# A change to a kernel

A Trainium2 kernel in raw Bass. Each change is traced through the code before it is run; then its result is given, and at the end why.

## The inputs

From the reference program:

~~~python
D_MODEL = 1024
BATCH = 1
SEQ = 256
DEPTH = 1
MEM_LEN = 256
MLA_NOPE = 128
MLA_ROPE = 64
MLA_V = 128
MLA_HEADS = D_MODEL // MLA_V
MLA_KV_RANK = 256
GLA_HEADS = 4
GLA_DK = D_MODEL // 2 // GLA_HEADS
GLA_DV = D_MODEL // GLA_HEADS
GLA_GATE_RANK = 16
GLA_GATE_NORMALIZER = 16.0
GLA_CHUNK = 64
MEM_HEADS = 4
MEM_DQK = 64
MEM_DV = D_MODEL // MEM_HEADS
N_BRANCHES = 3
D_FF = 4 * D_MODEL
ATTN_BLOCK = 128
ROPE_THETA = 10000.0
EPS = 1e-6
IN_SPLITS = (
    MLA_HEADS * (MLA_NOPE + MLA_ROPE),
    MLA_KV_RANK,
    MLA_ROPE,
    GLA_HEADS * GLA_DK,
    GLA_HEADS * GLA_DK,
    GLA_HEADS * GLA_DV,
    GLA_GATE_RANK,
    GLA_HEADS * GLA_DV,
    MEM_HEADS * MEM_DQK,
    N_BRANCHES * D_MODEL,
)
D_IN = sum(IN_SPLITS)
GRID_W = 64
CTX_LEN = 256
HEAD_DIM = 64
A_HEADS = 8
A_KV_HEADS = 2
A_GROUPS = A_HEADS // A_KV_HEADS
B_HEADS = 8
B_KV_HEADS = 2
B_GROUPS = B_HEADS // B_KV_HEADS
WINDOW = 128
BLOCK = 128
D_FF_2 = 2816
CONV_WIDTH = 3
LN_EPS = 1e-5
N_MOD = 6
def setup_inputs(seed=0):
    out = dict(first_inputs(seed))
    for name, value in second_inputs(seed + 1).items():
        if name != "x":
            out[name + "_2"] = value
    return out
def setup_inputs(seed=0):
    import zlib
    import numpy as np
    out = dict(_drawn_inputs(seed))
    spreads = {}
    factors = {'g_mix': 4.041,
     'b_gate': 8.0,
     'g_ckv': 8.0,
     'g_q_nope': 8.0,
     'g_k_nope': 8.0,
     'g_q_rope': 8.0,
     'g_k_rope': 8.0,
     'b_gla_gate': 8.0,
     'g_gla_out': 8.0,
     'g_mem': 8.0,
     'g_q_mem': 8.0,
     'g_k_mem': 8.0,
     'g_ffn': 3.334,
     'ctx_2': 8.0,
     'c_ctx_2': 6.141,
     'b_mod_2': 5.738,
     'b_in_2': 8.0,
     'attn_sink_2': 8.0,
     'q_norm_g_2': 8.0,
     'k_norm_g_2': 8.0,
     'w_branch_b_2': 2.958,
     'ln1_b_2': 2.876,
     'conv_b_2': 8.0,
     'ln2_b_2': 2.85}
    for name, (base, spread) in spreads.items():
        noise = np.random.default_rng([zlib.crc32(name.encode()), seed]).standard_normal(out[name].shape)
        drawn = base * np.exp(spread * noise) if base else spread * noise
        out[name] = jnp.asarray(drawn.astype(out[name].dtype))
    for name, factor in factors.items():
        out[name] = (out[name] * factor).astype(out[name].dtype)
    return out
~~~

## The kernel

This version passes the check below. Parts that the changes do not touch are left out, as marked.

~~~python
from contextlib import ExitStack
import numpy as np
import concourse.bass as bass
import concourse.mybir as mybir
F32 = mybir.dt.float32
F32R = mybir.dt.float32r
I32 = mybir.dt.int32
I8 = mybir.dt.int8
ALU = mybir.AluOpType
ACT = mybir.ActivationFunctionType
AX = mybir.AxisListType
P = 128
D = 1024
SEQ = 256
T = SEQ // P
KT = D // P
NEG = -1e30
EPS = 1e-6
H_MLA, NOPE, ROPE, V_MLA, KV_RANK = 8, 128, 64, 128, 256
H_GLA, DK_GLA, DV_GLA, GATE_RANK = 4, 128, 256, 16
# ... lines 21 to 35 left out
UNIT = 2
COLS = 512
AHEAD = 3
class Order:
    def __init__(self, eng, sem):
        self.eng, self.sem, self.n, self.i, self.per = eng, sem, 0, None, 0
    def done(self, ins):
        self.n += 1
        ins.then_inc(self.sem, 1)
        self.eng.wait_ge(self.sem, self.n if self.i is None else self.n + self.per * self.i)
# ... lines 46 to 51 left out
def panels():
    out = [(f"MK{c}", KT, 1) for c in range(3)]
    out += [("AQ", KT, 2)]
    out += [(n, KT, 1) for n in ("CK", "GQ", "GK", "V0", "V1", "R0", "R1", "Q0", "Q1", "Q2", "G20", "G21")]
    out += [(f"UKV{c}", KV_RANK // P, 1) for c in range(4)]
    out += [(f"G{b}{c}", KT, 1) for b in (1, 0) for c in range(2)]
    out += [("WO0", KT, 1), ("WO1", KT, 1), ("CX", KT, 2)]
    out += [(f"WU{c}", KT, 1) for c in range(D_FF // COLS)]
    out += [("WD0", D_FF // P, 1), ("WD1", D_FF // P, 1)]
    out += [(f"IN{c}", KT, 1) for c in range(7)]
    out += [("BA0", KT // 2, 1), ("BA1", KT // 2, 1), ("BB0", KT // 2, 1), ("BB1", KT // 2, 1)]
    out += [("OUT0", KT, 1), ("OUT1", KT, 1)]
    out += [(f"UP{c}", KT, 2) for c in range(FF2 // (COLS // 2))]
# ... lines 65 to 67 left out
class Plan:
    def __init__(self):
        self.no, self.unit, self.landed, self.cols = {}, {}, [], []
        loads = [0] * RING
        for i, (name, kts, per_unit) in enumerate(panels()):
            self.no[name], self.unit[name] = i, len(self.landed)
            for u in range(len(self.landed), len(self.landed) + kts // UNIT):
# ... lines 75 to 80 left out
PLAN = Plan()
def uses(names, banks=2):
    return {n: (i % banks, i // banks) for i, n in enumerate(names)}
def t_names():
    g = lambda n, k: [f"{n}.{i}" for i in range(k)]
# ... lines 86 to 94 stand in the diff
    out += ["modt.10", "mod.11"] + g("kB", 2) + ["modt.11"] + g("qB", 2)
    out += attention_t("AB", 2 * HEADS * T)
    out += g("oab", 4) + g("ym", 4) + g("gate1", 2) + g("x3", 4)
# ... lines 98 to 100 left out
def attention_t(name, n, extra=()):
    out = []
    for i in range(n + 1):
        if i < n:
            out.append(f"{name}.PT{i}")
        if i >= 1:
            out.append(f"{name}.O{i - 1}")
        out += extra[i:i + 1]
    return out
T_USE = uses(t_names())
S_USE = uses([f"MEM.{i}" for i in range(H_MEM)] + ["gla.0.0", "gla.0.1", "gla.off"]
             + [f"gla.{s}.{t}" for s in range(1, 8) for t in range(T)]
             + [f"MLA.{i}" for i in range(H_MLA)] + [f"AB.{i}" for i in range(2 * HEADS * T)])
LT_ORDER = ["me", "h", "y", "hc", "h2", "x2", "oab", "ym", "x3"]
def hybrid_kernel(nc, a, out):
    ctx = ExitStack()
    with ctx:
        def sem(name):
            return ctx.enter_context(nc.semaphore(name))
        def sb(name, shape, dt=F32, scope=ctx):
            return scope.enter_context(nc.sbuf_tensor(name, shape, dt))
# ... lines 122 to 124 left out
        raw = sb("raw", [P, RING, UNIT, COLS])
        whi = sb("whi", [P, RING, UNIT, COLS], F32R)
        wlo = sb("wlo", [P, RING, UNIT, COLS], F32R)
# ... lines 128 to 134 stand in the diff
        ccol = sb("ccol", [P, 4, 2 * FT2])
# ... lines 136 to 144 stand in the diff
        probT = sb("probT", [P, 2, COLS])
        work = sb("work", [P, T, D])
        stat = sb("stat", [P, 8, 16])
# ... lines 148 to 167 left out
        def ar(at, *shape):
            v = arena[:, at:at + int(np.prod(shape))]
            if len(shape) == 1:
                return v
            names = "abcd"[:len(shape)]
            return v.rearrange(f"p ({' '.join(names)}) -> p {' '.join(names)}", **dict(zip(names, shape)))
        o_mem = ar(0, T, D)
        r_gla = ar(2048, T, D)
        o_mla = ar(4096, T, D)
        gqT, gkT = ar(4096, H_GLA, SEQ), ar(5120, H_GLA, SEQ)
        mqT, mkT = ar(4096, 2, SEQ), ar(4608, 2, SEQ)
        decay = ar(6144, H_GLA, SEQ)
        eq, ek = ar(7168, 512), ar(7680, 512)
        rsig = ar(5120, T, COLS)
        angle, turns = ar(13312, T, 64), ar(13440, T, 64)
        q = ar(8192, T, 1536)
        kvm = ar(8192, T, 1280)
        kv = ar(11264, T, 2048)
        memx = ar(11264, T, D)
        attn = ar(11264, 3, H_GLA, P)
        og = ar(6144, T, H_GLA, DV_GLA)
        zb, ze = ar(11264, H_GLA, SEQ), ar(12288, H_GLA, SEQ)
        zflag = ar(13312, H_GLA * T, P)
        wg, aT = ar(14336, 512), ar(14848, SEQ)
        ck = ar(15360, T, 320)
        aq = ar(16000, T, 272)
        gv = ar(16544, T, D)
        gq, gk = ar(18592, T, 512), ar(19616, T, 512)
        gqd, gkd = ar(18592, H_GLA, SEQ), ar(19616, H_GLA, SEQ)
        qnT, knT = ar(15360, H_MLA, SEQ), ar(17408, H_MLA, SEQ)
        qrT, kpT = ar(19456, H_MLA // 2, SEQ), ar(20480, SEQ)
        kpe = work[:, 0, 512:768].rearrange("p (t c) -> p t c", t=T)
        room = ar(4096, T * H_MLA, NOPE)
        rope_sq = prob[:].rearrange("p a b -> p (a b)").rearrange("p (h c) -> p h c", c=ROPE)
        qh = ar(8192, T * H_MLA, NOPE + ROPE)
        kh = ar(11264, T * H_MLA, NOPE + V_MLA)[:, :, 0:NOPE]
        og_heads = ar(6144, T * H_GLA, DV_GLA)
        og_sq = probT[:].rearrange("p a b -> p (a b)").rearrange("p (h c) -> p h c", c=DV_GLA)
        vrow = [ar(4096 + 128 * i, 128) for i in range(3)]
        ltb = [sb(f"ltb_{n}", [P, KT, SEQ], F32R) for n in ("hi", "lo")]
# ... lines 208 to 212 left out
        three = ExitStack()
        qkv = sb("qkv", [P, T, 1536], F32, three)
        qT = [sb(f"qT_{b}", [P, HEADS // 2, SEQ], F32, three) for b in "ab"]
        kT = [sb(f"kT_{b}", [P, KVH, 2 * SEQ], F32, three) for b in "ab"]
# ... lines 217 to 226 stand in the diff
        conv = sb("conv", [P, 4, SEQ], F32, four)
        sig = sb("sig", [P, 2, SEQ], F32, four)
        tap = sb("tap", [P, 4, 4], F32, four)
        four.close()
        landed = [sem(f"weights_landed{i}") for i in range(RING)]
        hi_ready, split_ready, unit_used = sem("hi_ready"), sem("split_ready"), sem("unit_used")
        panel_out = [sem(f"panel_out{i}") for i in range(2)]
        t_full = [sem(f"turned_full{i}") for i in range(2)]
        t_free = [sem(f"turned_free{i}") for i in range(2)]
        s_full = [sem(f"scores_full{i}") for i in range(2)]
# ... lines 237 to 243 stand in the diff
        gate_in, gate_sig = sem("gate_in"), sem("gate_sigmoid")
        up_done, up_hi = sem("up_done"), sem("up_hi")
        conv_lin, conv_sig, conv_mul = sem("conv_lin"), sem("conv_sig"), sem("conv_mul")
        gla_exp, gla_in = sem("gla_exp"), sem("gla_in")
        act_order, dve_order, pool_order = sem("act_order"), sem("dve_order"), sem("pool_order")
        stored = sem("stored")
        once = {}
        def ev(name):
            if name not in once:
                once[name] = sem(name)
            return once[name]
        BIASED = ["G20", "G21", "G10", "G11", "G00", "G01", "CX"] + [f"IN{c}" for c in range(7)]
        STEPS = {"MEM": (0, H_MEM), "MLA": (H_MEM, H_MLA), "AB": (H_MEM + H_MLA, 2 * HEADS * T)}
# ... lines 257 to 260 left out
        def rows(w, k):
            return w[k * UNIT * P:(k + 1) * UNIT * P, :].rearrange("(k p) n -> p k n", p=P)
        def loads_of(name, k):
            w, w2 = a["w_in"], a["w_in_2"]
            kind, c = name.rstrip("0123456789"), int("".join(ch for ch in name if ch.isdigit()) or 0)
            if kind == "MK":
                first, n = [(0, 256), (256, COLS), (256 + COLS, COLS)][c]
                return [(0, rows(a["w_mem_kv"], k)[:, :, first:first + n])]
            if kind == "AQ":
                return [(0, rows(w, k)[:, :, COL["a"]:COL["a"] + GATE_RANK]),
                        (GATE_RANK, rows(w, k)[:, :, COL["qm"]:COL["qm"] + 256])]
            if kind == "CX":
                return [(0, rows(w2, k)[:, :, 512:768]), (256, rows(w2, k)[:, :, 1280:1536])]
            if kind == "CK":
                return [(0, rows(w, k)[:, :, COL["ck"]:COL["ck"] + 320])]
            if kind == "G":
                first = COL["gates"] + (c // 10) * D + (c % 10) * COLS
                return [(0, rows(w, k)[:, :, first:first + COLS])]
# ... lines 279 to 289 left out
        def _(sp):
            sp.dma_start(memx, a["mem"].rearrange("(t p) d -> p t d", p=P)).then_inc(ev("mem_landed"), 16)
            sp.dma_start(x[:], a["x"].rearrange("(t p) d -> p t d", p=P)).then_inc(ev("x_landed"), 16)
            def bias_load(name):
# ... lines 294 to 301 left out
                src = a["b_in_2"][int(name[2:]) * COLS:][:COLS] if name.startswith("IN") else \
                    a["b_gate"][int(name[1]) * D + int(name[2]) * COLS:][:COLS]
                sp.dma_start(bias[:, n % 2], src.partition_broadcast(P)).then_inc(bias_landed[n % 2], 16)
            def panel(name):
                for k in range(units_of(name)):
                    u = PLAN.unit[name] + k
                    if k == units_of(name) - 1 and name in n_gate:
                        bias_load(name)
                    sp.wait_ge(split_ready, u + 1)
                    if name.startswith("DN"):
                        for kk in range(UNIT):
                            r = (UNIT * k + kk) * P
                            sp.dma_start(raw[:, u % RING, kk], a["w_down_2"][r:r + P, COLS * int(name[2]):][:, 0:COLS])\
                              .then_inc(landed[u % RING], 16)
                        continue
                    for first, src in loads_of(name, k):
                        sp.dma_start(raw[:, u % RING, :, first:first + src.shape[2]], src)\
                          .then_inc(landed[u % RING], 16)
            for name in PLAN.no:
                if name.startswith("WU"):
                    if name == "WU0":
                        u0 = PLAN.unit[name]
                        with sp.Fori(0, D_FF // COLS) as c:
                            for k in range(KT // UNIT):
                                sp.wait_ge(split_ready, u0 + k + 1 + 4 * c)
                                sp.dma_start(raw[:, (u0 + k) % RING],
                                             rows(a["w_up"], k)[:, :, bass.ds(COLS * c, COLS)])\
                                  .then_inc(landed[(u0 + k) % RING], 16)
                elif name.startswith("UP"):
                    if name == "UP0":
                        u0 = PLAN.unit[name]
                        with sp.Fori(0, FF2 // 256) as c:
                            for k in range(KT // UNIT):
                                sp.wait_ge(split_ready, u0 + k + 1 + 4 * c)
                                for e in range(2):
                                    sp.dma_start(raw[:, (u0 + k) % RING, :, 256 * e:256 * e + 256],
                                                 rows(a["w_up_2"], k)[:, :, bass.ds(FF2 * e + 256 * c, 256)])\
                                      .then_inc(landed[(u0 + k) % RING], 16)
                else:
                    panel(name)
                if name == "G11":
                    b, k = T_USE["qr.1"]
                    sp.wait_ge(t_full[b], k + 1)
                    sp.dma_start(ar(8192, T, D), a["ctx_2"].rearrange("(t p) d -> p t d", p=P))\
                      .then_inc(ev("ctx_landed"), 16)
                if name == "OUT1":
                    b, k = T_USE["ym.3"]
                    sp.wait_ge(t_full[b], k + 1)
# ... lines 350 to 356 left out
                sp.wait_ge(ev("y_ready"), t + 1)
                sp.dma_start(out[t * P:(t + 1) * P, :], x[:, t, :]).then_inc(stored, 16)
            sp.wait_ge(stored, 16 * T)
# ... lines 360 to 366 stand in the diff
            pool.affine_select(out=ident[:], in_=ident[:], compare_op=ALU.not_equal, fill=1.0, base=0,
                               pattern=[[-1, P]], channel_multiplier=1).then_inc(ev("ident_ready"), 1)
            pool.affine_select(out=keep_past[:], in_=keep_past[:], compare_op=ALU.is_ge, fill=NEG, base=0,
# ... lines 370 to 376 stand in the diff
            for i in range(16):
                f = np.float32(10000.0) ** (-np.float32(i) / np.float32(16))
                ins = pool.memset(freq[:, 32 + i:64:16], float(np.float32(f)))
# ... lines 380 to 385 left out
            pool.sem_inc(ev("grid_ready"), 1)
# ... lines 387 to 393 left out
                if n < 6:
                    order.done(ins)
            ins.then_inc(ev("gmask_ready"), 1)
# ... lines 397 to 404 stand in the diff
            def unit(name, k, lhs, n=COLS, first_kt=None, i=None, per=0):
                u, (s, cnt) = PLAN.unit[name] + k, PLAN.bank(name)
                du, dc = (per * i, per // 8 * i) if i is not None else (0, 0)
                kt0 = UNIT * k if first_kt is None else first_kt
                last = k == units_of(name) - 1
                if k == 0:
                    pe.wait_ge(panel_out[s], cnt + 1 + dc)
                pe.wait_ge(split_ready, RING + u + 1 + du)
                for t in range(T):
                    for kk in range(UNIT):
                        tok = slice(t * P, (t + 1) * P)
                        pairs = [(1, whi), (0, whi), (0, wlo)]
                        for j, (part, w) in enumerate(pairs):
                            ins = pe.matmul(acc[s][:, t, 0:n], lhs[part][:, kt0 + kk, tok], w[:, u % RING, kk, 0:n],
                                            start=(k == 0 and kk == 0 and j == 0),
                                            stop=(last and kk == UNIT - 1 and j == 2))
                ins.then_inc(unit_used, 1)
            def panel(name, lhs, n=COLS, new=None):
                for k in range(units_of(name)):
                    if new:
                        lt_wait(new, k)
                    unit(name, k, lhs, n)
            def t_begin(name):
                b, k = T_USE[name]
                pe.wait_ge(t_free[b], k + 1)
                return tb[b], t_full[b]
            def turn_tokens(name, src, kts=KT, ready=None):
                for g in range(kts // 2):
# ... lines 433 to 435 left out
                    for kk in range(2):
                        for t in range(T):
                            c = P * (2 * g + kk)
                            ins = pe.transpose(bank[:, 256 * kk + P * t:256 * kk + P * t + P],
# ... lines 440 to 445 left out
            def attend(name, n, scores, blocks, values, fill_a=None, fill_b=None, after=None):
# ... lines 447 to 450 left out
                for i in range(n + 1):
# ... lines 452 to 465 left out
                    if i >= 1:
                        b, k = T_USE[f"{name}.PT{i - 1}"]
# ... lines 468 to 471 left out
                        after(i)
            def mod_panel(c):
# ... lines 474 to 485 stand in the diff
                b, k = T_USE[f"mod.{c}"]
                pe.wait_ge(t_free[b], k + 2)
                bank, full = t_begin(f"modt.{c}")
                for j in range(4):
                    ins = pe.transpose(bank[:, 2 * j:2 * j + 2], modrow[:, P * j:P * j + P], ident[0:2, 0:2])
                ins.then_inc(full, 1)
# ... lines 492 to 499 left out
            turn_tokens("me", work)
            panel("MK0", lta, 256, new="me")
            panel("MK1", lta)
            panel("MK2", lta)
            pe.wait_ge(ev("h_scaled"), T)
            turn_tokens("h", work)
            panel("AQ", lta, NARROW["AQ"], new="h")
            panel("CK", lta, NARROW["CK"])
# ... lines 508 to 513 left out
            panel("GQ", lta)
            b, k = T_USE["aT"]
# ... lines 516 to 558 left out
            for s in range(9):
# ... lines 560 to 580 left out
                elif s >= 2:
                    mod_turn(s // 2 - 1)
# ... lines 583 to 585 left out
            for t in range(T):
                for g in range(2):
                    bank, full = t_begin(f"go.{2 * t + g}")
# ... lines 589 to 595 left out
                    ins.then_inc(full, 1)
            pe.wait_ge(ev("ckT_ready"), 1)
            for c in range(4):
# ... lines 599 to 607 stand in the diff
                for j in range(2):
                    for t in range(T):
# ... lines 610 to 615 stand in the diff
                    for t in range(T):
                        ins = pe.transpose(bank[:, 256 * j + P * t:256 * j + P * t + P],
                                           work[:, t, 0:512][:, P * (2 * g + j):P * (2 * g + j) + P], ident[:])
# ... lines 619 to 628 left out
                        c = 256 * (2 * g + j)
                        ins = pe.transpose(bank[:, 256 * j + P * t:256 * j + P * t + P], kv[:, t, c:c + P], ident[:])
                ins.then_inc(full, 1)
# ... lines 632 to 638 stand in the diff
                    o = bank[:, P * t:P * t + P * (t + 1)]
                    pe.matmul(o, qnT[:, h, P * t:P * t + P], knT[:, h, 0:P * (t + 1)], start=True, stop=False)
                    ins = pe.matmul(o, qrT[lane, h // 2, P * t:P * t + P], kpT[lane, 0:P * (t + 1)],
                                    start=False, stop=True)
                return ins
            def mla_values(h, bank, pT):
                for t in range(T):
                    for kt in range(t + 1):
                        ins = pe.matmul(bank[:, P * t:P * t + P], pT[:, P * (t + kt):P * (t + kt) + P],
                                        kv[:, kt, 256 * h + P:256 * h + 2 * P], start=(kt == 0), stop=(kt == t))
                return ins
            attend("MLA", H_MLA, mla_scores, 3, mla_values, lambda i: fill(["G00", "G01"], i, 1))
            mod_panel(6)
            turn_tokens("y", r_gla, ready="branches_mixed")
            panel("WO0", lta, new="y")
            mod_turn(6)
            panel("WO1", lta)
            mod_panel(7)
            pe.wait_ge(ev("ctx_landed"), 16)
            turn_tokens("hc", ar(8192, T, D))
            mod_turn(7)
            panel("CX", lta, new="hc")
            pe.wait_ge(ev("h2_scaled"), T)
            turn_tokens("h2", work)
            def up_turn(c, i=None):
                pe.wait_ge(up_done, c + 1 + (2 * i if i is not None else 0))
                for g in range(2):
                    b, k = T_USE[f"WU{c}.{g}"]
                    pe.wait_ge(t_free[b], k + 1 + (2 * i if i is not None else 0))
                    for kk in range(2):
                        for t in range(T):
                            ins = pe.transpose(tb[b][:, 256 * kk + P * t:256 * kk + P * t + P],
                                               up[c % 2][:, t, P * (2 * g + kk):P * (2 * g + kk) + P], ident[:])
                    ins.then_inc(t_full[b], 1)
            panel("WU0", ltb, new="h2")
# ... lines 674 to 702 left out
            for br, (kn, qn) in enumerate((("kA", "qA"), ("kB", "qB"))):
# ... lines 704 to 723 left out
                if br == 0:
                    mod_turn(10)
                    mod_panel(11)
            for g in ("kA.0", "kA.1", "qA.0", "qA.1", "kB.0", "kB.1", "qB.0", "qB.1"):
                b, k = T_USE[g]
# ... lines 729 to 736 left out
            def ab_values(i, bank, pT):
                br, h, t = ab_step(i)
                for kt in range(4):
                    v = qkv[:, kt, 768 * br + 640:768 * br + 768] if kt < 2 else \
                        kvx[:, kt - 2, 256 * br + 128:256 * br + 256]
                    ins = pe.matmul(bank[:, 0:HD], pT[:, P * kt:P * kt + P], v[:, HD * (h // GROUP):][:, 0:HD],
                                    start=(kt == 0), stop=(kt == 3))
# ... lines 744 to 747 left out
            b, k = T_USE[f"AB.O{2 * HEADS * T - 1}"]
            pe.wait_ge(t_free[b], k + 2)
            b, k = T_USE[f"AB.O{2 * HEADS * T - 2}"]
# ... lines 751 to 758 left out
            turn_tokens("ym", ym, ready="ym_ready")
            panel("OUT0", lta, new="ym")
            panel("OUT1", lta)
# ... lines 762 to 767 stand in the diff
                    ins.then_inc(full, 1)
            gate_rows("gate1")
            pe.wait_ge(ev("x3_ready"), T)
            turn_tokens("x3", x)
            def conv_turn(c, i=None):
                s, k = PLAN.bank(f"UP{c}")
                pe.wait_ge(panel_out[s], k + 2 + (i if i is not None else 0))
                for g in range(2):
                    b, k = T_USE[f"UP{c}.{g}"]
                    pe.wait_ge(t_free[b], k + 1 + (2 * i if i is not None else 0))
                    for kk in range(2):
                        for t in range(T):
                            ins = pe.transpose(tb[b][:, 256 * kk + P * t:256 * kk + P * t + P],
                                               upv[c % 2][:, t, P * (2 * g + kk):P * (2 * g + kk) + P], ident[:])
                    ins.then_inc(t_full[b], 1)
            panel("UP0", ltb, new="x3")
# ... lines 784 to 789 left out
            for c in range(2):
                for k in range(FT2 // UNIT):
# ... lines 792 to 800 left out
        def _(act):
# ... lines 802 to 810 left out
            def ahead(pos):
                while cursor[0] < min(pos + AHEAD, PLAN.units):
                    split(cursor[0])
                    cursor[0] += 1
# ... lines 815 to 830 left out
            def t_out(name, dst, n=COLS, scale=1.0, parts=None):
                b, k = T_USE[name]
                act.wait_ge(t_full[b], k + 1)
                act.activation(dst, tb[b][0:(parts or P), 0:n], ACT.Copy, scale=scale).then_inc(t_free[b], 1)
            def attend(name, n, exps, at_scores, at_turn, blocks, after=None):
# ... lines 836 to 842 left out
                for i in range(n):
# ... lines 844 to 846 left out
                    if i >= 2:
                        b, k = T_USE[f"{name}.O{i - 2}"]
                        act.wait_ge(t_full[b], k + 1)
# ... lines 850 to 872 left out
            act.activation(sic[:], vcol[:, ROWS["c_2"][0]:ROWS["c_2"][0] + 16], ACT.Sigmoid).then_inc(ev("c_sig"), 1)
# ... lines 874 to 877 left out
            act.activation(rot[:, 0:2], rot[:, 0:2], ACT.Sin).then_inc(ev("rot_ready"), 1)
# ... lines 879 to 915 left out
            def gate(name):
                ahead(last_unit(name) + 1)
                act.wait_ge(gate_in, BIASED.index(name) + 1)
                p = acc[PLAN.bank(name)[0]]
                act.activation(p[:], p[:], ACT.Sigmoid).then_inc(gate_sig, 1)
            u0 = PLAN.unit["V1"]
            attend("MEM", H_MEM, mem_exps, lambda i: u0 + 4 * max(i - 1, 0), lambda i: u0 + 4 * i + 2, 4, mem_after)
            b, k = T_USE[f"MEM.O{H_MEM - 1}"]
            act.wait_ge(t_full[b], k + 1)
            evac("Q0", q[:, :, 0:COLS])
            for name, dst, f in (("gqT", gqT, DK_GLA ** -0.5), ("gkT", gkT, 1.0)):
# ... lines 927 to 929 left out
            for s in range(1, 9):
# ... lines 931 to 937 left out
                elif s in (6, 8):
                    gate(f"G2{s // 2 - 3}")
            for t in range(T):
                for g in range(2):
                    t_out(f"go.{2 * t + g}", og[:, t, 2 * g:2 * g + 2, :].rearrange("p a b -> p (a b)"))
# ... lines 943 to 949 left out
            b, k = T_USE["go.3"]
# ... lines 951 to 954 left out
                act.activation(og_sq[:, h % 4], og_heads[:, h], ACT.Square, accum_out=stat[:, 6, h:h + 1]).then_inc(ev("og_sum"), 1)
            ahead(PLAN.unit["G10"] + 3)
            act.wait_ge(ev("kk_free"), 1)
# ... lines 958 to 972 stand in the diff
                for t, (first, n) in enumerate(((0, P), (P, 2 * P))):
                    ins = act.activation(prob[:, slot, first:first + n], bank[:, first:first + n], ACT.Exp,
                                         bias=soft[:, slot, 2 + t:3 + t], scale=(NOPE + ROPE) ** -0.5,
# ... lines 976 to 983 stand in the diff
            ahead(PLAN.unit["CX"])
            for t in range(T):
# ... lines 986 to 990 left out
            lt_act("hc", lta)
            ahead(PLAN.unit["WU0"])
            lt_act("h2", ltb)
            def up_hi_of(c, i=None):
                d = 2 * i if i is not None else 0
                for g in range(2):
                    b, k = T_USE[f"WU{c}.{g}"]
                    act.wait_ge(t_full[b], k + 1 + d)
                    ft = 4 * c + 2 * g
                    dst = ff[0][:, ft:ft + 2, :] if i is None else ff[0][:, bass.ds(8 * i + ft, 2), :]
# ... lines 1001 to 1056 left out
            def conv_of(c, i=None):
                d = i if i is not None else 0
                act.wait_ge(ev("tap_ready"), c + 1 + 2 * d)
                for j in range(4):
                    b, k = T_USE[f"UP{c}.{j // 2}"]
                    act.wait_ge(t_full[b], k + 1 + 2 * d)
                    act.activation(conv[:, j], tb[b][:, 256 * (j % 2):256 * (j % 2) + 256], ACT.Identity,
                                   bias=tap[:, 3, j:j + 1], scale=tap[:, 1, j:j + 1]).then_inc(conv_lin, 1)
                b, k = T_USE[f"UP{c}.0"]
                act.wait_ge(t_free[b], k + 2 + 2 * d)
                act.activation(sig[:], conv[:, 0:2], ACT.Sigmoid).then_inc(conv_sig, 1)
            def conv_hi(c, i=None):
                d = i if i is not None else 0
                act.wait_ge(ev("conv_prod"), c + 1 + 2 * d)
                dst = actT[0][:, 2 * c:2 * c + 2, :] if i is None else actT[0][:, bass.ds(4 * i + 2 * c, 2), :]
# ... lines 1072 to 1093 left out
            for c in range(2):
                evac(f"DN{c}", work[:, :, COLS * c:COLS * c + COLS])
            sqrt("ln2", stat[:, 1, 4:6])
        @block.vector
        def _(dve):
            order = Order(dve, dve_order)
            done = order.done
# ... lines 1101 to 1107 stand in the diff
                dve.wait_ge(hi_ready, u + 1 + (per * i if i is not None else 0))
                n = PLAN.cols[u]
                dve.tensor_tensor(wlo[:, s, :, 0:n], raw[:, s, :, 0:n], whi[:, s, :, 0:n].bitcast(F32), ALU.subtract)\
                   .then_inc(split_ready, 1)
            cursor = [0]
            def ahead(pos):
                while cursor[0] < min(pos + AHEAD, PLAN.units):
                    split(cursor[0])
                    cursor[0] += 1
# ... lines 1117 to 1127 left out
            def biased(name, dst):
# ... lines 1129 to 1131 left out
                frees(name, dve.tensor_tensor(dst, p[:], bias[:, n % 2].unsqueeze(1).broadcast_to([P, T, COLS]),
                                              ALU.add))
                dve.sem_inc(bias_used, 1)
            def lt_dve(name, lt, scale=None, shift=None):
# ... lines 1136 to 1140 left out
                for g in range(4):
                    b, k = T_USE[f"{name}.{g}"]
                    if lt_done(name, g) > 2:
                        dve.wait_ge(lt_ready, lt_done(name, g) - 2)
                    dve.wait_ge(t_full[b], k + 1)
# ... lines 1146 to 1177 left out
            def mod_row(c):
                b, k = T_USE[f"mod.{c}"]
                dve.wait_ge(t_full[b], k + 1)
                dve.tensor_copy(modrow[:], tb[b][0:2, :]).then_inc(t_free[b], 1)
                dve.sem_inc(mod_free, 1)
            def mod_out(c):
                b, k = T_USE[f"modt.{c}"]
                dve.wait_ge(t_full[b], k + 1)
                m = tb[b][:, 0:8].rearrange("p (j e) -> p j e", e=2)
                if c < 4:
                    done(dve.tensor_tensor(modx[:, 4 * c:4 * c + 4], m[:, :, 1], col("b_mod_2", 4 * c, 4), ALU.add))
                dve.tensor_tensor(modc[:, 4 * c:4 * c + 4], m[:, :, 0], col("b_mod_2", 4 * c, 4), ALU.add)\
                    .then_inc(t_free[b], 1)
                dve.wait_ge(t_free[b], k + 2)
            def attend(name, n, maxima, sums, weigh, at_scores, at_turn, after=None):
# ... lines 1193 to 1199 left out
                for i in range(n + 1):
# ... lines 1201 to 1207 left out
                    if i >= 1:
                        b, k = T_USE[f"{name}.O{i - 1}"]
                        dve.wait_ge(t_full[b], k + 1)
# ... lines 1211 to 1213 left out
            def mean_square(s, name):
                dve.wait_ge(ev(f"{name}_sum"), T)
                dve.tensor_scalar(stat[:, s, 2:4], stat[:, s, 0:2], 1.0 / D, EPS, ALU.mult, ALU.add)\
# ... lines 1217 to 1219 left out
            for t in range(T):
                dve.tensor_scalar(work[:, t], memx[:, t], stat[:, 0, 2 + t:3 + t], None, ALU.mult)\
                   .then_inc(ev("me_scaled"), 1)
            for g, dst in enumerate((vcol[:], ccol[:, 0:2], ccol[:, 2:4])):
                b, k = T_USE[f"vec.{g}"]
                dve.wait_ge(t_full[b], k + 1)
# ... lines 1226 to 1229 left out
            dve.sem_inc(ev("vec_ready"), 1)
            ahead(0)
            mean_square(1, "h")
            lt_dve("me", lta, col("g_mem", 0, 8))
            dve.wait_ge(ev("me_scaled"), T)
            dve.sem_inc(ev("memx_free"), 1)
            inverse("h", stat[:, 1, 2:4])
            for t in range(T):
                dve.tensor_scalar(work[:, t], x[:, t], stat[:, 1, 2 + t:3 + t], None, ALU.mult)\
                   .then_inc(ev("h_scaled"), 1)
            dve.wait_ge(ev("c_sig"), 1)
            done(dve.tensor_tensor(sic[:], sic[:], vcol[:, ROWS["c_2"][0]:ROWS["c_2"][0] + 16], ALU.mult))
            dve.sem_inc(ev("sic_ready"), 1)
            ahead(PLAN.unit["MK1"])
            dve.wait_ge(ev("grid_ready"), 1)
# ... lines 1245 to 1251 stand in the diff
                    done(dve.tensor_scalar(angle[:, t, first:first + n], freq[:, first:first + n], p, None, ALU.mult))
            magic = 1.5 * 2.0 ** 23
            done(dve.tensor_scalar(turns, angle, float(1 / (2 * np.pi)), magic, ALU.mult, ALU.add))
            done(dve.tensor_scalar(turns, turns, magic, None, ALU.subtract))
            rest = 2 * np.pi
            for bits in (5, 14, 23, 60):
# ... lines 1258 to 1260 left out
                done(dve.scalar_tensor_tensor(angle, turns, -part, angle, ALU.mult, ALU.add))
            pi = float(np.nextafter(np.float32(np.pi), np.float32(0)))
            done(dve.tensor_scalar(rot[:, 0], angle, pi, -pi, ALU.min, ALU.max))
            done(dve.scalar_tensor_tensor(turns, rot[:, 0], -1.0, rot[:, 0], ALU.mult, ALU.max))
            dve.tensor_scalar(rot[:, 1], turns, -1.0, float(np.pi / 2), ALU.mult, ALU.add)\
                .then_inc(ev("rot_arg"), 1)
            ahead(PLAN.unit["AQ"])
            lt_dve("h", lta, col("g_mix", 0, 8))
# ... lines 1269 to 1278 left out
            b, k = T_USE["h.3"]
            dve.wait_ge(t_full[b], k + 1)
            scratch = work[:, 0, 0:256].rearrange("p (h c) -> p h c", c=DQ_MEM)
# ... lines 1282 to 1286 left out
            for t in range(T):
                squares(ck[:, t:t + 1, 0:256], work[:, t:t + 1, 0:256], stat[:, 3, t:t + 1])
# ... lines 1289 to 1294 left out
            for g in range(2):
                b, k = T_USE[f"z.{g}"]
                dve.wait_ge(t_full[b], k + 1)
# ... lines 1298 to 1302 left out
            dve.sem_inc(ev("zb_ready"), 1)
            inverse("mm", stat[:, 2, :])
            dve.wait_ge(ev("gains_landed"), 16 * len(GAIN))
            for i, (v, s, gain) in enumerate(views):
                done(dve.tensor_tensor(v, v, spread(s, DQ_MEM), ALU.mult))
                done(dve.tensor_tensor(v, v, GAIN[gain].unsqueeze(1).broadcast_to([P, H_MEM, DQ_MEM]), ALU.mult))
                if i % 2 == 1:
                    dve.sem_inc(ev(("mqT_normed", "mkT_normed")[i // 2]), 1)
# ... lines 1311 to 1319 left out
            dve.sem_inc(ev("ck_normed"), 1)
            ahead(PLAN.unit["V1"])
            b, k = T_USE["ck"]
            dve.wait_ge(t_full[b], k + 1)
# ... lines 1324 to 1328 left out
            dve.sem_inc(ev("ck_turned"), 1)
# ... lines 1330 to 1353 left out
            def gate_in_psum(name):
                p, n = panel_wait(name), n_gate[name]
                dve.wait_ge(bias_landed[n % 2], 16 * (n // 2 + 1))
                dve.tensor_tensor(p[:], p[:], bias[:, n % 2].unsqueeze(1).broadcast_to([P, T, COLS]), ALU.add)\
                   .then_inc(gate_in, 1)
                dve.wait_ge(gate_in, n + 1)
                dve.sem_inc(bias_used, 1)
            def gate_on(name, branch):
                dve.wait_ge(gate_sig, n_gate[name] + 1)
                part = slice(COLS * int(name[2]), COLS * int(name[2]) + COLS)
                frees(name, dve.tensor_tensor(branch[:, :, part], branch[:, :, part], acc[PLAN.bank(name)[0]][:], ALU.mult))
# ... lines 1365 to 1438 left out
            gate_on("G21", o_mem)
            for v in (modc[:, 8:16], modx[:, 8:16]):
                done(dve.tensor_scalar(v, v, 1.0, None, ALU.add))
            dve.wait_ge(ev("qq_sq"), 2)
            done(dve.tensor_reduce(stat[:, 4, :], room, AX.X, ALU.add))
            done(dve.tensor_reduce(stat[:, 5, :], rope_sq, AX.X, ALU.add))
            done(var(stat[:, 4, :], NOPE))
            var(stat[:, 5, :], ROPE).then_inc(ev("qq_var"), 1)
            dve.sem_inc(ev("kk_free"), 1)
# ... lines 1448 to 1452 left out
            rope(kpe[:, :, 0:32], kpe[:, :, 32:64], x1, x2, rot[:, 1, :, 0:32], rot[:, 0, :, 0:32], work[:, :, 768:800])
# ... lines 1454 to 1458 left out
            done(dve.tensor_tensor(qh[:, :, NOPE:], qh[:, :, NOPE:],
                                   GAIN["g_q_rope"].unsqueeze(1).broadcast_to([P, T * H_MLA, ROPE]), ALU.mult))
            ahead(PLAN.unit["G10"] + 1)
            for t in range(T):
                y = work[:, t, 0:512].rearrange("p (h c) -> p h c", c=ROPE)
                x12 = qh[:, H_MLA * t:H_MLA * t + H_MLA, NOPE:]
                ang = [rot[:, f, t, 0:32].unsqueeze(1).broadcast_to([P, H_MLA, 32]) for f in (1, 0)]
                rope(y[:, :, 0:32], y[:, :, 32:64], x12[:, :, 0:32], x12[:, :, 32:], *ang,
                     work[:, t, 768:1024].rearrange("p (h c) -> p h c", c=32))
                ahead(PLAN.unit["G10"] + 2 + t)
            dve.sem_inc(ev("q_normed"), 1)
            dve.wait_ge(ev("kk_sq"), 1)
            done(dve.tensor_reduce(stat[:, 2, :], room, AX.X, ALU.add))
            var(stat[:, 2, :], NOPE).then_inc(ev("kk_var"), 1)
            ahead(PLAN.unit["G11"])
            inverse("kk", stat[:, 2, :])
# ... lines 1475 to 1480 stand in the diff
            inverse("og", stat[:, 6, 0:8])
            for t in range(T):
                for h in range(H_GLA):
                    v = r_gla[:, t, DV_GLA * h:DV_GLA * h + DV_GLA]
# ... lines 1485 to 1497 stand in the diff
                done(dve.tensor_tensor(diagonal, diagonal, keep_past[:].unsqueeze(1).broadcast_to([P, 2, P]), ALU.add))
                done(dve.tensor_reduce(s[:, 0:1], bank[:, 0:P], AX.X, ALU.max))
# ... lines 1500 to 1507 stand in the diff
                   lambda i: u0 + max(i - 1, 0), lambda i: u0 + min(i + 1, 8), mla_after)
            for g in (0, 1):
                b, k = T_USE[f"MLA.O{H_MLA - 1 - g}"]
                dve.wait_ge(t_free[b], k + 2)
            for c in range(2):
                part = slice(COLS * c, COLS * c + COLS)
                gate_on(f"G0{c}", o_mla)
                done(dve.tensor_tensor(r_gla[:, :, part], r_gla[:, :, part], o_mla[:, :, part], ALU.add))
                dve.sem_inc(ev("branches_mixed"), 1)
            mod_row(6)
            lt_dve("y", lta)
            for c in range(2):
                name, part = f"WO{c}", slice(COLS * c, COLS * c + COLS)
                p = panel_wait(name)
                frees(name, dve.tensor_tensor(x[:, :, part], x[:, :, part], p[:], ALU.add))
                dve.sem_inc(ev("x1_ready"), 1)
                if c == 0:
                    mod_out(6)
            mod_row(7)
            dve.wait_ge(ev("h2_sum"), T)
            dve.tensor_scalar(stat[:, 1, 2:4], stat[:, 1, 0:2], 1.0 / D, EPS, ALU.mult, ALU.add)\
                .then_inc(ev("h2_var"), 1)
            lt_dve("hc", lta, modx[:, 8:16], modx[:, 0:8])
            mod_out(7)
            inverse("h2", stat[:, 1, 2:4])
            for t in range(T):
                dve.tensor_scalar(work[:, t], x[:, t], stat[:, 1, 2 + t:3 + t], None, ALU.mult)\
# ... lines 1535 to 1599 left out
            def branch(br):
# ... lines 1601 to 1606 left out
                dve.sem_inc(ev(f"{kn}_normed"), 1)
# ... lines 1608 to 1617 left out
                dve.sem_inc(ev(f"{qn}_normed"), 1)
# ... lines 1619 to 1657 left out
            for br in range(2):
                for c in range(2):
# ... lines 1660 to 1664 left out
                    else:
                        frees(name, dve.tensor_tensor(g, p[:], g, ALU.mult))
                        done(dve.tensor_tensor(ym[:, :, part], ym[:, :, part], g, ALU.add))
                        dve.sem_inc(ev("ym_ready"), 1)
            lt_dve("ym", lta)
            def gated_residual(name, src, first):
                for g in range(2):
                    if g == 1:
                        b, k = T_USE[f"{name}.0"]
                        dve.wait_ge(t_full[b], k + 1)
# ... lines 1675 to 1677 left out
                    dve.sem_inc(ev(f"{name}_diag"), 1)
                for g in range(2):
# ... lines 1680 to 1682 left out
                    dve.wait_ge(t_full[b], k + 1)
                    done(dve.tensor_tensor(work[:, :, part], work[:, :, part],
                                           tb[b][:].unsqueeze(1).broadcast_to([P, T, COLS]), ALU.mult))
                    dve.sem_inc(t_free[b], 1)
                    done(dve.scalar_tensor_tensor(x[:, :, part], x[:, :, part], ALPHA, work[:, :, part], ALU.mult,
                                                  ALU.add))
            def layer_norm(name, each):
# ... lines 1690 to 1696 left out
                var(stat[:, 1, 4:6], D, LN_EPS).then_inc(ev(f"{name}_var"), 1)
                inverse(name, stat[:, 1, 4:6])
                dve.wait_ge(ev(f"{name}_landed"), 32)
                for t in range(T):
# ... lines 1701 to 1703 left out
                    dve.sem_inc(ev(each), 1)
# ... lines 1705 to 1707 left out
            dve.sem_inc(ev("ln1_done"), 1)
# ... lines 1709 to 1713 left out
            def conv_taps(c, i=None):
                d = i if i is not None else 0
                for j in range(4):
# ... lines 1717 to 1724 left out
                    if j % 2 == 1:
                        dve.sem_inc(t_free[b], 1)
# ... lines 1727 to 1729 left out
                dve.sem_inc(ev("conv_prod"), 1)
# ... lines 1731 to 1779 left out
~~~

## The check

Each version is built for the chip and then run in the instruction-level simulator with its race detector on. The run must end, and the outputs must be finite and agree with the reference within bounds. A version can fail by a data race, a semaphore race, a deadlock, NaN or inf, wrong values, a read of memory that it has not written, or a refusal by the build. The simulator fills memory that was never written with NaN and refuses most reads of bytes that still belong to an earlier tile.

## Change 1, to the kernel above

~~~diff
--- before.py
+++ after.py
@@ -86,9 +86,9 @@
     mod = lambda first, n: [f"{v}.{c}" for c in range(first, first + n) for v in ("mod", "modt")]
     out = g("vec", 3) + g("me", 4) + g("h", 4) + ["aT", "z.0", "z.1", "mqT", "mkT", "ck"]
     out += attention_t("MEM", H_MEM)
-    out += g("gqT", 2) + g("gkT", 2) + mod(0, 4) + g("go", 4) + ["mod.4", "modt.4", "mod.5"]
+    out += g("gqT", 2) + g("gkT", 2) + mod(0, 4) + g("go", 4) + ["mod.4", "modt.4", "mod.5", "modt.5"]
     out += ["qn.0", "qn.1", "qn.2", "qn.3", "qr.0", "qr.1", "kp"] + g("kn", 4)
-    out += ["modt.5"] + attention_t("MLA", H_MLA)
+    out += attention_t("MLA", H_MLA)
     out += ["mod.6"] + g("y", 4) + ["modt.6", "mod.7"] + g("hc", 4) + ["modt.7"] + g("h2", 4)
     out += [f"WU{c}.{i}" for c in range(8) for i in range(2)]
     out += ["mod.8"] + g("x2", 4) + ["modt.8", "mod.9"] + g("kA", 2) + ["modt.9", "mod.10"] + g("qA", 2)
@@ -128,7 +128,6 @@
         x = sb("x_res", [P, T, D])
         lta = [sb(f"lta_{n}", [P, KT, SEQ], F32R) for n in ("hi", "lo")]
         ident = sb("ident", [P, P])
-        ones = sb("ones", [P, P])
         keep_past = sb("keep_past", [P, P])
         keep_next = sb("keep_next", [P, P])
         vcol = sb("vcol", [P, 96])
@@ -136,9 +135,9 @@
         modc = sb("modc", [P, 48])
         modx = sb("modx", [P, 16])
         sic = sb("sic", [P, 16])
-        rot = sb("rot", [P, 3, T, 64])
+        rot = sb("rot", [P, 2, T, 64])
         bias = sb("bias", [P, 2, COLS])
-        wm = sb("wm", [P, 2, UNIT, COLS])
+        wm = sb("wm", [P, KT // UNIT, UNIT, COLS])
         modrow = sb("modrow", [2, COLS])
         turn = sb("turn", [P, 2, COLS])
         prob = sb("prob", [P, 2, COLS])
@@ -217,10 +216,11 @@
         kdup = sb("kdup", [P, 4, T, KVH * 2 * HD], F32, three)
         gate2 = sb("gate2", [P, T, 2 * D], F32, three)
         oab = sb("oab", [P, T, D], F32, three)
-        ym = sb("ym", [P, T, D], F32, three)
+        ym = work
         three.close()
         four = ExitStack()
         diag = sb("diag", [P, 4, P], F32, four)
+        ones = sb("ones", [P, P], F32, four)
         lnrow = sb("lnrow", [P, 2, D], F32, four)
         actT = [sb(f"act_{n}", [P, FT2, SEQ], F32R, four) for n in ("hi", "lo")]
         upv = [prob, probT]
@@ -237,7 +237,7 @@
         s_free = [sem(f"scores_free{i}") for i in range(2)]
         lt_hi, lt_ready = sem("stationary_hi"), sem("stationary_ready")
         soft_ready = sem("maxima_ready")
-        mod_landed = [sem(f"mod_landed{i}") for i in range(2)]
+        mod_landed = [sem(f"mod_landed{i}") for i in range(KT // UNIT)]
         mod_free = sem("mod_free")
         bias_landed = [sem(f"bias_landed{i}") for i in range(2)]
         bias_used = sem("bias_used")
@@ -360,7 +360,6 @@
         @block.gpsimd
         def _(pool):
             order = Order(pool, pool_order)
-            pool.memset(ones[:], 1.0).then_inc(ev("ones_ready"), 1)
             for m, fill in ((ident, 0.0), (keep_past, 0.0), (keep_next, 0.0), (gmask, 0)):
                 ins = pool.memset(m[:], fill)
             order.done(ins)
@@ -370,7 +369,7 @@
                                pattern=[[-1, P]], channel_multiplier=1)
             pool.affine_select(out=keep_next[:], in_=keep_next[:], compare_op=ALU.is_ge, fill=NEG, base=0,
                                pattern=[[1, P]], channel_multiplier=-1).then_inc(ev("keeps_ready"), 1)
-            freq = rot[:, 2, 0, :]
+            freq = ar(13568, 64)
             for i in range(32):
                 f = np.float32(1.0) / (np.float32(10000.0) ** np.float32(2 * i / np.float32(ROPE)))
                 pool.memset(freq[:, i:i + 1], float(np.float32(f)))
@@ -397,8 +396,11 @@
             with pool.Fori(0, 6 * D // COLS) as c:
                 for k in range(KT // UNIT):
                     pool.wait_ge(mod_free, 4 * c + k + 1)
-                    pool.dma_start(wm[:, k % 2], rows(a["w_mod_2"], k)[:, :, bass.ds(COLS * c, COLS)])\
-                        .then_inc(mod_landed[k % 2], 16)
+                    pool.dma_start(wm[:, k], rows(a["w_mod_2"], k)[:, :, bass.ds(COLS * c, COLS)])\
+                        .then_inc(mod_landed[k], 16)
+            b, k = T_USE["ym.3"]
+            pool.wait_ge(t_full[b], k + 1)
+            pool.memset(ones[:], 1.0).then_inc(ev("ones_ready"), 1)
         @block.tensor
         def _(pe):
             pe.sem_inc(unit_used, RING)
@@ -474,12 +476,12 @@
                 bank, full = t_begin(f"mod.{c}")
                 if c == 0:
                     pe.wait_ge(ev("sic_ready"), 1)
-                pe.wait_ge(mod_free, 4 * c + 2)
+                pe.wait_ge(mod_free, 4 * c + 4)
                 for k in range(KT // UNIT):
-                    pe.wait_ge(mod_landed[k % 2], 16 * (2 * c + k // 2 + 1))
+                    pe.wait_ge(mod_landed[k], 16 * (c + 1))
                     for kk in range(UNIT):
                         kt = UNIT * k + kk
-                        ins = pe.matmul(bank[0:2, :], sic[:, kt:kt + KT + 1:KT], wm[:, k % 2, kk],
+                        ins = pe.matmul(bank[0:2, :], sic[:, kt:kt + KT + 1:KT], wm[:, k, kk],
                                         start=(kt == 0), stop=(kt == KT - 1))
                     ins.then_inc(mod_free if kt < KT - 1 else full, 1)
             def mod_turn(c):
@@ -599,9 +601,9 @@
                 unit(f"UKV{c}", 0, ckT)
             panel("G10", lta)
             mod_panel(4)
-            panel("G11", lta)
             mod_turn(4)
             mod_panel(5)
+            mod_turn(5)
             pe.wait_ge(ev("q_normed"), 1)
             for g in range(4):
                 bank, full = t_begin(f"qn.{g}")
@@ -610,6 +612,7 @@
                         c = 192 * (2 * g + j)
                         ins = pe.transpose(bank[:, 256 * j + P * t:256 * j + P * t + P], q[:, t, c:c + P], ident[:])
                 ins.then_inc(full, 1)
+                unit("G11", g, lta)
             for g in range(2):
                 bank, full = t_begin(f"qr.{g}")
                 for j in range(2):
@@ -632,7 +635,6 @@
             for g in ("kn.2", "kn.3"):
                 b, k = T_USE[g]
                 pe.wait_ge(t_free[b], k + 2)
-            mod_turn(5)
             def mla_scores(h, bank):
                 lane = slice(64 * (h % 2), 64 * (h % 2) + 64)
                 for t in range(T):
@@ -762,6 +764,7 @@
             def gate_rows(name):
                 for g in range(2):
                     bank, full = t_begin(f"{name}.{g}")
+                    pe.wait_ge(ev("ones_ready"), 1)
                     pe.wait_ge(ev(f"{name}_diag"), g + 1)
                     for j in range(4):
                         ins = pe.matmul(bank[:, P * j:P * j + P], ones[:], diag[:, j, :], start=True, stop=True)
@@ -958,15 +961,14 @@
             act.activation(room, kh, ACT.Square).then_inc(ev("kk_sq"), 1)
             ahead(PLAN.unit["G11"])
             sqrt("kk", stat[:, 2, 0:16])
-            ahead(PLAN.unit["G11"] + 1)
             gate("G10")
             sqrt("og", stat[:, 6, 0:8])
             for g in range(4):
+                ahead(PLAN.unit["G11"] + g)
                 t_out(f"qn.{g}", qnT[:, 2 * g:2 * g + 2, :].rearrange("p a b -> p (a b)"), scale=col("g_q_nope"))
             for g in range(2):
                 t_out(f"qr.{g}", qrT[:, 2 * g:2 * g + 2, :].rearrange("p a b -> p (a b)"))
             t_out("kp", kpT, 256)
-            gate("G11")
             for g in range(4):
                 t_out(f"kn.{g}", knT[:, 2 * g:2 * g + 2, :].rearrange("p a b -> p (a b)"), scale=col("g_k_nope"))
             def mla_exps(i, slot, bank):
@@ -976,8 +978,8 @@
                                          accum_out=soft[:, slot, 4 + t:5 + t])
                 return ins
             def mla_after(i):
-                if i in (3, 7):
-                    gate(f"G0{i // 4}")
+                if i in (0, 3, 7):
+                    gate(("G11", "G00", "G01")[(i + 1) // 4])
             u0 = PLAN.unit["G00"]
             attend("MLA", H_MLA, mla_exps, lambda i: u0 + max(i - 1, 0), lambda i: u0 + i + 1, 3, mla_after)
             lt_act("y", lta)
@@ -1101,7 +1103,7 @@
             for s in panel_out + t_free + s_free:
                 dve.sem_inc(s, 1)
             dve.sem_inc(split_ready, RING)
-            dve.sem_inc(mod_free, 2)
+            dve.sem_inc(mod_free, KT // UNIT)
             dve.sem_inc(bias_used, 2)
             def split(u, i=None, per=0):
                 s = u % RING
@@ -1245,7 +1247,7 @@
             dve.wait_ge(ev("pos_landed"), 16)
             done(dve.tensor_copy(stat[:, 7, 6:8], stat[:, 7, 4:6].bitcast(I32)))
             done(dve.tensor_copy(stat[:, 7, 8:9], stat[:, 7, 2:3].bitcast(I32)))
-            freq = rot[:, 2, 0, :]
+            freq = ar(13568, 64)
             for t in range(T):
                 for first, n, p in ((0, 32, stat[:, 7, 6 + t:7 + t]), (32, 16, stat[:, 7, t:t + 1]),
                                     (48, 16, stat[:, 7, 8:9])):
@@ -1475,6 +1477,9 @@
             done(dve.tensor_tensor(kh, kh, spread(stat[:, 2, :], NOPE), ALU.mult))
             dve.sem_inc(ev("k_normed"), 1)
             gate_in_psum("G10")
+            for c in (4, 5):
+                mod_row(c)
+                mod_out(c)
             dve.wait_ge(ev("og_sum"), T * H_GLA)
             var(stat[:, 6, 0:8], DV_GLA).then_inc(ev("og_var"), 1)
             ahead(PLAN.unit["G11"] + 1)
@@ -1485,13 +1490,6 @@
                     ins = dve.scalar_tensor_tensor(v, og[:, t, h], stat[:, 6, 4 * t + h:4 * t + h + 1], v, ALU.mult, ALU.mult)
             done(ins)
             gate_on("G10", r_gla)
-            mod_row(4)
-            mod_out(4)
-            mod_row(5)
-            gate_in_psum("G11")
-            gate_on("G11", r_gla)
-            done(dve.tensor_tensor(r_gla, r_gla, o_mem, ALU.add))
-            mod_out(5)
             dve.wait_ge(ev("keeps_ready"), 1)
             def mla_maxima(i, s, bank):
                 diagonal = bank[:].rearrange("p (a b) -> p a b", b=256)[:, :, 0:P]
@@ -1500,8 +1498,11 @@
                 done(dve.tensor_reduce(s[:, 1:2], bank[:, P:3 * P], AX.X, ALU.max))
                 return neg(s, 2, (NOPE + ROPE) ** -0.5)
             def mla_after(i):
-                if i in (3, 7):
-                    gate_in_psum(f"G0{i // 4}")
+                if i in (0, 3, 7):
+                    gate_in_psum(("G11", "G00", "G01")[(i + 1) // 4])
+                if i == 1:
+                    gate_on("G11", r_gla)
+                    done(dve.tensor_tensor(r_gla, r_gla, o_mem, ALU.add))
             u0 = PLAN.unit["G00"]
             attend("MLA", H_MLA, mla_maxima, sums2,
                    lambda i, r, bank: weigh2(o_mla[:, :, V_MLA * i:V_MLA * i + V_MLA], bank, r, V_MLA),
~~~

### Trace

1. Hunks in order.
   - T_USE: modt.5 moves to just after mod.5, ahead of qn.0.
   - `ones` leaves the common scope (-512 B).
   - rot goes from 3 planes to 2 (-512 B); wm from 2 slots to 4 (+8192 B).
   - `ym = work` (-8192 B in scope three); `ones` joins scope four.
   - mod_landed has 4 semaphores.
   - Pool: the ones memset moves after the mod loop, behind ym.3; freq moves to ar(13568, 64); wm is indexed by k.
   - PE mod_panel: mod_free and mod_landed thresholds change.
   - PE: mod_turn(5) moves up; the G11 units interleave with qn.0..3.
   - PE gate_rows: new wait on ones_ready.
   - ACT: `ahead(G11 + 1)` becomes `ahead(G11 + g)` in the qn loop; gate G11 moves into mla_after(0).
   - DVE: initial mod_free is 4; freq moves; mod_row/mod_out 4 and 5 move up; G11's gating moves into the MLA steps.

2. Turn banks. Let mod.4 sit on bank p. Then modt.4 is on q, mod.5 p, modt.5 q, qn.0 p, qn.1 q, qn.2 p, qn.3 q, qr.0 p, qr.1 q. PE issues mod_panel(4), mod_turn(4), mod_panel(5), mod_turn(5), then qn, which matches the list. DVE runs mod_row(4), mod_out(4), mod_row(5), mod_out(5). Is modrow overwritten while PE still reads it? `mod_out(4)` waits `t_full` of modt.4 before mod_row(5) writes. That closes it.

3. Space. Scope three was 12288+8192+8192+8192+16384+8192+8192 = 69632 B and is now 61440. Scope four is now 2048+512+8192+45056+4096+2048+64 = 62016. The larger of scopes three and four falls 7616 B; outside the scopes the growth is 8192-512-512 = 7168. With these two scopes the net is -448 B, so there it fits; the other scopes are not counted.

4. mod pipeline. mod_free starts at 4 and gains 3 from PE and 1 from DVE per panel. Pool at c=0 needs 1..4, met at once. At c=1, k=0 it needs 5, PE's release of slot 0. At c=1, k=3 it needs 8, which includes mod_row(0). At c=11, k=3 it needs 48 = 4 + 4*11. PE waits 4c+4 before panel c, so its new increments cannot mix with the previous panel's last one. mod_landed[k] counts one DMA per panel, and the next into that slot needs mod_free, so 16*(c+1) names one transfer. Closed.

5. freq. ar(13568, 64) covers 13568..13632. memx ends at 13312, angle and turns end at 13568. zflag (13312..14336) overlaps, but it overlaps angle and turns too, whose DVE work follows the freq reads. Pool writes it under the new view and DVE waits `grid_ready`. The zflag writer is not printed.

6. ones. In scope four it lies at bytes 2048..2560, over qkv. Pool waits for t_full of ym.3, which follows the attention reads of qkv by PE's program order; the Trainium skill states that MATMULs complete in program order. gate_rows waits `ones_ready`. Whether some unprinted line waits ones_ready earlier cannot be told.

7. ym in work. DVE's `lt_dve("ym", lta)` waits t_full of the ym groups before gated_residual writes work, so PE's reads are over. Unprinted uses of work in the window are not visible.

8. G11's accumulator. It now stays occupied until gate_on in DVE's mla_after(1). G01 takes the same bank about four MLA steps in, behind panel_out. The names ("G11","G00","G01")[(i+1)//4] give 0, 1, 2 for i = 0, 3, 7, keeping BIASED order. o_mem (0..2048) and r_gla (2048..4096) are apart from o_mla (4096..6144). No cycle appears in the printed part.

9. Does the new ACT loop ask for a weight unit that cannot arrive yet? Each G panel has KT // UNIT = 4 units, and the order is G10, G11, G00, G01, so unit G00 = G11 + 4. `ahead(pos)` splits `while cursor[0] < min(pos + AHEAD, PLAN.units)` with AHEAD = 3.
   - Earlier `ahead(G11)`: splits through G11+2.
   - g=0: nothing new, then t_out qn.0.
   - g=1: `ahead(G11+1)` splits G11+3, which SP loads within panel G11, then t_out qn.1.
   - g=2: `ahead(G11+2)` has bound G11+5, so it must split G11+4, the first unit of G00, before t_out qn.2.
   - The old code stopped at `ahead(G11+1)`, bound G11+4, until kp had been taken out, so it never reached G00 here.

10. When does G00's first unit load? SP walks PLAN.no in order. After panel G11 it runs `if name == "G11":` with `b, k = T_USE["qr.1"]` and `sp.wait_ge(t_full[b], k + 1)`, then the ctx_2 load, and only then panel("G00"). So that load is issued only after PE finishes qr.1.

11. Can PE reach qr.1? qn.2 needs qn.0's release, given at g=0; qn.3 needs qn.1's, given at g=1. G11 unit 3 needs split G11+3, for which ACT's half comes at g=1 and DVE's at `ahead(G11 + 1)`, after og_var. Then `t_begin("qr.0")` waits `t_free[b] >= k + 1` on bank p, last held by qn.2. Its release is ACT's `t_out("qn.2")`, which sits behind `ahead(G11+2)` in ACT's stream. qr.1 follows qr.0 in PE's stream.

12. Does ACT's split really wait for the load? Its body is not printed, but DVE's split waits only hi_ready before reading raw, so arrival of raw must be covered on ACT's side, by `landed`. The cycle is ACT (landed of G11+4) → SP (t_full of qr.1) → PE (t_free after qn.2) → ACT. t_full on bank q holds exactly k before qr.1, so no other increment satisfies SP. DVE holds no way out, since only ACT empties qn.2.

13. Weighing. The wait cycle at g=2 is on every schedule and comes before MLA, ones or ym are exercised. The open points of steps 5 to 7 are later or rest on unseen lines. The forecast is that the run stops with ACT, SP and PE waiting on each other.

Verdict before the run: it deadlocks (chance of passing: 3 in 100).

### Result

The version deadlocked.

~~~text
DeadlockException: Deadlock detected!
simulate(): machine quiescent with 37 timeline(s) still parked — deadlock:
  core 0 I-219: parked on SemWait { wait: SyncWait { sync_type: semaphore, id: 109, ant_name: Some("turned_full0"), wait_mode: sem_ge_imm, wait_value: Some(26), wait_reg: None }, receive_overhead_ns: 0 }
  core 0 I-2221: parked on SemWait { wait: SyncWait { sync_type: semaphore, id: 112, ant_name: Some("turned_free1"), wait_mode: sem_ge_imm, wait_value: Some(25), wait_reg: None }, receive_overhead_ns: 29 }
  core 0 I-5737: parked on SemWait { wait: SyncWait { sync_type: semaphore, id: 100, ant_name: Some("weights_landed0"), wait_mode: sem_ge_imm, wait_value: Some(336), wait_reg: None }, receive_overhead_ns: 4 }
  core 0 I-7437: parked on SemWait { wait: SyncWait { sync_type: semaphore, id: 104, ant_name: Some("hi_ready"), wait_mode: sem_ge_imm, wait_value: Some(77), wait_reg: None }, receive_overhead_ns: 7 }
[cut]
~~~

## Trying a fix

Steps 9 to 12 found this cycle: `weights_landed0` 336 and `hi_ready` 77 belong to unit 76, G00's first; `turned_full0` 26 to qr.1; `turned_free1` 25 to qr.0. ACT's pre-split must stop at G11+3, because SP's wait protects q from ctx_2. The message is cut.

~~~diff
--- before.py
+++ after.py
@@ -965,5 +965,5 @@
             sqrt("og", stat[:, 6, 0:8])
             for g in range(4):
-                ahead(PLAN.unit["G11"] + g)
+                ahead(PLAN.unit["G11"] + min(g, 1))
                 t_out(f"qn.{g}", qnT[:, 2 * g:2 * g + 2, :].rearrange("p a b -> p (a b)"), scale=col("g_q_nope"))
             for g in range(2):
~~~

With `min(g, 1)` the bound stays at G11+4, so ACT splits no G00 unit before qn.2, qn.3, qr.0 and qr.1 are taken out, and G11's four units still get split. No space or count changes. What stays open lies later: G11's gating inside `mla_after`, whose place in `attend` is left out, `ym` sharing `work`, and the late `ones`. Those parts were never reached, so a hidden fault is possible but less likely than a pass. Chance of passing: 77 in 100.

The patched version passed the check.

The run bears out the cycle, and the check found no other fault behind it; the patched version was not run on a chip. The patch cures the fault. It gives up ACT's early split of G00's first two units at g=2 and g=3, but G11 stays interleaved with qn. "must stop at G11+3" is too strong: to protect q, SP's wait has to precede the ctx_2 load, not G00's loads.

## Why change 1 failed

The rule comes from the code: an in-order stream must not demand a load that is gated on its own later release. Before the change, ACT's stop at `ahead(G11 + 1)` until kp was out kept to it. A chip would hang too, since these waits are in the program and the ScalarE queue is strict FIFO by the Trainium skill.

The trace in hindsight. Steps 9 to 11 decided it and hold. The bank letters of step 2, on which they rest, agree with a recount.

Step 12 rested on ACT's unprinted split waiting on `landed`; the message confirms it. Steps 5 to 7 left unprinted uses of zflag, ones_ready and work open; the pass of the patched version shows that the simulator found no fault there. Step 8's "about four MLA steps" leaned on left-out lines.

To carry over. When a prefetch call with lookahead is put in front of a release, or its bound there is raised, add the lookahead to find the furthest unit it demands, then check whether that unit's load waits on work that needs the release.
